# A change to a kernel

A Trainium2 kernel in Tile. Each change is traced through the code before it is run; then its result is given, and at the end why.

## The inputs

From the reference program:

~~~python
D_MODEL = 1024
BATCH = 1
SEQ = 512
DEPTH = 1
MEM_LEN = 256
CONV_W = 512
CONV_WIDTH = 3
ATT_HEADS = 8
ATT_DH = 64
ATT_W = ATT_HEADS * ATT_DH
MOBA_BLOCK = 256
MOBA_TOPK = 3
Q_CHUNK = 16
MEM_HEADS = 4
MEM_DH = 128
MEM_W = MEM_HEADS * MEM_DH
NUM_BUCKETS = 32
MAX_EXACT = NUM_BUCKETS // 2
MAX_DISTANCE = 1024
D_FF = 2816
FFN_CONV_WIDTH = 3
N_BRANCHES = 3
RMS_EPS = 1e-6
NEG = -1e30
IN_SPLITS = [CONV_W, CONV_W, CONV_W, ATT_W, ATT_W, ATT_W, MEM_W, D_MODEL, D_MODEL, D_MODEL]
IN_COLS = sum(IN_SPLITS)
IN_OFFSETS = list(np.cumsum(IN_SPLITS)[:-1])
HG_HEADS = 4
HG_DK = 128
HG_DV = 128
HG_WIDTH = HG_HEADS * HG_DV
SA_HEADS = 4
SA_DH = 64
SA_WIDTH = SA_HEADS * SA_DH
MEM_DH_2 = 64
MEM_WIDTH = MEM_HEADS * MEM_DH_2
MIX_WIDTH = HG_WIDTH + SA_WIDTH + MEM_WIDTH
IDX_HEADS = 8
IDX_DH = 64
TOPK_MAX = 256
N_MEM = 256
D_FF_2 = -(-8 * D_MODEL // (3 * 256)) * 256
CHUNK = 64
Q_BLOCK = 128
EPS = 1e-6
IN_WIDTH = sum(IN_SIZES)
f32 = jnp.float32
def setup_inputs(seed=0):
    out = dict(first_inputs(seed))
    for name, value in second_inputs(seed + 1).items():
        if name != "x":
            out[name + "_2"] = value
    return out
def setup_inputs(seed=0):
    import zlib
    import numpy as np
    out = dict(_drawn_inputs(seed))
    spreads = {}
    factors = {'g_mem': 7.573,
     'b_gate': 8.0,
     'ffn_conv_b': 5.857,
     'norm_mix_2': 6.531,
     'norm_mem_2': 41.967,
     'norm_ffn_2': 16.492,
     'hg_out_gain_2': 21.643,
     'sa_q_gain_2': 141.559,
     'sa_k_gain_2': 97.483,
     'mem_q_gain_2': 37.76,
     'mem_k_gain_2': 46.289}
    for name, (base, spread) in spreads.items():
        noise = np.random.default_rng([zlib.crc32(name.encode()), seed]).standard_normal(out[name].shape)
        drawn = base * np.exp(spread * noise) if base else spread * noise
        out[name] = __import__('jax').numpy.asarray(drawn.astype(out[name].dtype))
    for name, factor in factors.items():
        out[name] = (out[name] * factor).astype(out[name].dtype)
    return out
~~~

## The kernel

This version passes the check below. Parts that the changes do not touch are left out, as marked.

~~~python
import math
from contextlib import ExitStack
import numpy as np
import concourse.bass as bass
import concourse.tile as tile
from concourse import mybir
F32 = mybir.dt.float32
F32R = mybir.dt.float32r
U32 = mybir.dt.uint32
AF = mybir.ActivationFunctionType
ALU = mybir.AluOpType
AX = mybir.AxisListType
P = 128
S = 512
D = 1024
NT = S // P
KD = D // P
# ... lines 18 to 22 left out
LEVELS = (16, 8, 4, 2, 1, 0)
# ... lines 24 to 30 left out
class Program:
    AHEAD = {"w": 2, "hold": 4, "res": 6}
    def __init__(self, load, slots=4):
        self.load, self.slots = load, slots
        self.jobs, self.bg, self.held, self.on_pool = [], {}, 0, False
    def job(self, fn, tiles=(), kind="w", step=True, prefetch=True):
        self.jobs.append((fn, [(t, kind, self.on_pool) for t in tiles], step, prefetch))
    def ctl(self, fn, prefetch=True):
        self.job(fn, step=False, prefetch=prefetch)
    def start(self, name, gen, rate=1.0):
        def f():
            assert name not in self.bg, name
            self.bg[name] = [gen(), rate, 0.0]
        self.ctl(f)
    def drain(self, name):
        def f():
            while name in self.bg:
                self.advance(name)
        self.ctl(f)
    def advance(self, name):
        try:
            next(self.bg[name][0])
        except StopIteration:
            del self.bg[name]
    def run(self):
        flat = [t for job in self.jobs for t in job[1]]
        got, first = [], 0
        for fn, tiles, step, prefetch in self.jobs:
            end = first + len(tiles)
            while prefetch and len(got) < len(flat):
                src, kind, on_pool = flat[len(got)]
                n = len(got)
                if n >= end and (n >= end + self.AHEAD[kind] or (kind != "res" and self.held >= self.slots)):
                    break
                got.append(self.load(src, kind == "res", on_pool))
                self.held += kind != "res"
            parts = fn(*got[first:end])
            if parts is not None:
                for _ in parts:
# ... lines 70 to 74 left out
            if step:
                self.tick()
    def tick(self):
        for name in list(self.bg):
            b = self.bg[name]
            b[2] += b[1]
            while name in self.bg and b[2] >= 1.0:
                b[2] -= 1.0
                self.advance(name)
def chain(*gens):
    def f():
        for g in gens:
            yield from g()
    return f
def body(tc, ctx, io):
    nc = tc.nc
    v_, a_, g_, pe = nc.vector, nc.scalar, nc.gpsimd, nc.tensor
    mm = pe.matmul
    pool = lambda name, bufs, **kw: ctx.enter_context(tc.tile_pool(name=name, bufs=bufs, reuse_waits="tile", **kw))
    cst = ctx.enter_context(tc.tile_pool(name="cst", bufs=1))
    rawp, wp, sp, tp, smp = pool("rawp", 3), pool("wp", 8), pool("sp", 35), pool("tp", 6), pool("smp", 24)
    psp = pool("psp", 8, space=bass.MemoryType.PSUM)
    drp = ctx.enter_context(tc.tile_pool(name="drp", bufs=1, space=bass.MemoryType.DRAM))
    ctx.enter_context(tc.manual_schedule())
    uid = [0]
    def nm(s):
        uid[0] += 1
        return f"{s}{uid[0]}"
    def slot(shape, dt=F32):
        return sp.tile(shape, dt, tag="s", name=nm("s"))
    def tmp():
        return tp.tile([P, 512], F32, tag="t", name=nm("t"))
    def small(n):
        return smp.tile([P, 16], F32, tag="sm", name=nm("m"))[:, :n]
    def bank():
        return psp.tile([P, 512], F32, tag="ps", name=nm("p"))
    def passes(out, sh, sl, mh, ml, start, stop):
        mm(out, sh, mh, start=start, stop=False)
        mm(out, sh, ml, start=False, stop=False)
        mm(out, sl, mh, start=False, stop=stop)
    def sub_lo(out, x, hi):
        v_.tensor_tensor(out=out, in0=x, in1=hi.bitcast(F32), op=ALU.subtract)
    def pool_scale(out, x, s=1.0):
        g_.tensor_scalar(out, x, s, 0.0, op0=ALU.mult, op1=ALU.add)
    def load_split(src, resident, on_pool):
        n = src.shape[-1]
        raw = rawp.tile([P, 1024], F32, tag="raw", name=nm("r"))[:, :n]
        nc.sync.dma_start(raw, src)
        if resident:
            hi, lo = slot([P, 1024], F32R), slot([P, 1024], F32R)
        else:
            hi = wp.tile([P, 1024], F32R, tag="w", name=nm("wh"))
            lo = wp.tile([P, 1024], F32R, tag="w", name=nm("wl"))
        a_.copy(hi[:, :n], raw)
        (g_ if on_pool else v_).tensor_tensor(out=lo[:, :n], in0=raw, in1=hi[:, :n].bitcast(F32), op=ALU.subtract)
        return hi, lo
    pr = Program(load_split)
    ident = cst.tile([P, P], F32, name="ident")
    vecs = cst.tile([P, NV], F32, name="vecs")
    hbg = cst.tile([P, 24], F32, name="hbg")
    gsc = cst.tile([P, 2], F32, name="gsc")
    negh = cst.tile([P, 16], F32, name="negh")
    one = cst.tile([P, 1], F32, name="one")
    causal = cst.tile([P, P], F32, name="causal")
    lmask = cst.tile([P, len(LEVELS), 32], F32, name="lmask")
    def vcol(c):
        return vecs[:, c:c + 1]
    def load_gain(name):
        t = slot([P, D])
        nc.sync.dma_start(t, io[name].to_broadcast([P, D]))
        return t
    def rsqrt_small(n, parts, scale, post=None):
        ms, rs = small(n), small(n)
        if len(parts) == 2:
            g_.tensor_scalar(ms, parts[0], parts[1], EPS, op0=ALU.add, op1=ALU.add)
        else:
            g_.tensor_scalar(ms, parts[0], scale, EPS, op0=ALU.mult, op1=ALU.add)
        g_.tensor_tensor(out=rs, in0=ms, in1=negh[:, :n], op=ALU.pow)
        if post is not None:
            r2 = small(n)
            pool_scale(r2, rs, post)
            rs = r2
        return rs
    def ssq(x, scale):
        acc = small(1)
        a_.activation(tmp(), x, AF.Square, scale=scale, accum_out=acc)
        return acc
    class Act:
# ... lines 163 to 173 left out
        def put_pair(self, j, t, ps, gain=None):
            self.alloc(j)
            cols = slice(t * P, (t + 1) * P)
            hi, lo = self.h[j][:, :, cols], self.l[j][:, :, cols]
            if gain is None:
                a_.copy(hi, ps)
                sub_lo(lo, ps, hi)
            else:
                a_.activation(hi, ps, AF.Copy, scale=gain)
                v_.scalar_tensor_tensor(lo, ps, gain, hi.bitcast(F32), op0=ALU.mult, op1=ALU.subtract)
# ... lines 184 to 186 left out
    class Chunks:
        def __init__(self):
            self.c = {}
        def put(self, k, x, on_pool=False):
            s = slot([P, 2, 512], F32R)
            self.c[k] = s
            if on_pool:
                pool_scale(s[:, 0, :], x)
            else:
                a_.copy(s[:, 0, :], x)
# ... lines 197 to 201 left out
    def transposes(srcs):
        ps = bank()
# ... lines 204 to 209 left out
    def norm_y(x, sq, gain):
        rs = rsqrt_small(1, sq, 1.0)
        y = slot([P, D])
        for hf in range(2):
            c = slice(hf * 512, hf * 512 + 512)
            v_.scalar_tensor_tensor(y[:, c], x[:, c], rs, gain[:, c], op0=ALU.mult, op1=ALU.mult)
# ... lines 216 to 224 left out
    def gemm_T(w, x, out, nk=KD, cols=(0, 512)):
        hi, lo = w
        c0, c1 = cols
        for k in range(nk):
            s = slice(k * P, (k + 1) * P)
            passes(out[:, c0:c1], hi[:, s], lo[:, s], x.hi(k)[:, c0:c1], x.lo(k)[:, c0:c1], k == 0, k == nk - 1)
            if k % 2 and k < nk - 1:
                yield
    def chunk(src, x, use, **kw):
        def f(w):
            o = bank()
            yield from gemm_T(w, x(), o, **kw)
            use(o)
        pr.job(f, [src])
    def head_chunks(srcs, x, uses, before):
        outs, ws = [], []
        def f(hf, n):
            def g(*w):
                if hf == n == 0:
                    outs.extend(bank() for _ in srcs)
                    ws.extend(w)
                for _ in gemm_T(ws[n], x(), outs[n], cols=(hf * 256, hf * 256 + 256)):
                    pass
                if hf:
                    pr.held -= 1
                    uses[n](outs[n])
            return g
        for hf in range(2):
            for n in range(len(srcs)):
                if (hf, n) in before:
                    pr.ctl(before[hf, n])
                pr.job(f(hf, n), srcs if hf == n == 0 else [], kind="hold")
    def tile_pass(out, x, k, t, w, kk, start, stop, n=512):
        hi, lo = w
        c = slice(t * P, (t + 1) * P)
        s = slice(kk * n, kk * n + n)
        passes(out[:, :n], x.hi(k)[:, c], x.lo(k)[:, c], hi[:, s], lo[:, s], start, stop)
    def gemm_N(srcs, x, use, nt=NT):
        outs = []
        n = len(srcs)
        def f(kp):
            def g(w):
                if kp == 0:
                    outs.extend(bank() for _ in range(nt))
                for kk in range(2):
                    i = 2 * kp + kk
                    for t in range(nt):
                        tile_pass(outs[t], x(), i, t, w, kk, i == 0, i == 2 * n - 1)
                        if (kk * nt + t) % 2 and kk * nt + t < 2 * nt - 1:
                            yield
                if kp == n - 1:
                    for t in range(nt):
                        use(t, outs[t])
                    outs.clear()
# ... lines 279 to 285 stand in the diff
            def g(w):
                if kp == 0:
                    outs.clear()
                    outs.extend(bank() for _ in range(NT))
                for kk in range(2):
# ... lines 291 to 301 stand in the diff
        def last(t):
            def g(*w):
                if t == 0:
                    ws.extend(w)
                    if res == npair:
                        outs.clear()
                        outs.extend(bank() for _ in range(NT))
                for n, wt in enumerate(ws):
                    for kk in range(2):
                        i = 2 * (npair - res + n) + kk
                        tile_pass(outs[t], x(), korder[i], t, wt, kk, i == 0, i == 2 * npair - 1)
                if late is not None and t >= 2:
                    late(t - 2)
                epi1(t, outs[t])
            return g
        for t in range(NT):
            pr.job(last(t), [src(1, kp) for kp in range(npair - res, npair)] if t == 0 else [], kind="res")
    xs, ys, st = {}, {}, {}
    nc.scalar.dma_start(ident, io["c_ident"])
    for t in range(NT):
        xs[t] = slot([P, D])
        nc.sync.dma_start(xs[t], io["x"][t * P:(t + 1) * P, :])
        if t == 0:
            gain = slot([P, D])
            nc.scalar.dma_start(gain, io["g_pre_mix"].to_broadcast([P, D]))
    g_.memset(negh, -0.5)
    g_.memset(one, 1.0)
    st["h"] = Act(KD)
    H = lambda: st["h"]
    def first_norm(t):
        sq = [ssq(xs[t][:, i * 512:i * 512 + 512], 1 / 32) for i in range(2)]
        ys[t] = norm_y(xs[t], sq, gain)
    def late_T(t):
        norm_T(ys.pop(t), put_h(st["h"], t))
    def start_consts():
# ... lines 337 to 342 left out
        nc.scalar.dma_start(lmask, io["c_lmask"])
        pool_scale(hbg, vecs[:, V_BG:V_BG + 24], 0.5)
        pool_scale(gsc[:, 0:1], vcol(V_SQ), 0.125)
        pool_scale(gsc[:, 1:2], vcol(V_MQ), 0.125)
    def before(t):
        def f():
            late_T(t)
            if t + 1 < NT:
# ... lines 351 to 353 left out
    def bias_rows():
        oneh = slot([33, 640])
        nc.scalar.dma_start(oneh, io["c_onehot"])
        rb = cst.tile([33, 8], F32, name="rb")
        g_.memset(rb[32:33, :], 1.0)
        nc.scalar.dma_start(rb[0:32, :], io["rel_bias"])
        yield
        rrow = slot([8, 640])
        for c0, c1 in ((0, 512), (512, 640)):
            ps = bank()
            mm(ps[:8, :c1 - c0], rb, oneh[:, c0:c1], start=True, stop=True)
            v_.tensor_copy(rrow[:, c0:c1], ps[:8, :c1 - c0])
        nc.scalar.dma_start(rdram, rrow[:, None, :].to_broadcast([8, P, 640]))
    def toeplitz(hd):
        t = tmp()
        base = rdram[hd]
        nc.scalar.dma_start(t, bass.AP(tensor=base.tensor, offset=base.offset + P - 1, ap=[[639, P], [1, 512]]))
        return t
    def stack_q(dst, s, ps, scale=1.0):
        r, o = slice(64 * s, 64 * s + 64), slice(64 - 64 * s, 128 - 64 * s)
        a_.activation(dst[r], ps[r], AF.Copy, scale=scale)
        v_.scalar_tensor_tensor(dst[o], ps[r], scale, dst[r].bitcast(F32), op0=ALU.mult, op1=ALU.subtract)
    def stack_k(dh, dl, s, ps):
        r, o = slice(64 * s, 64 * s + 64), slice(64 - 64 * s, 128 - 64 * s)
        a_.copy(dh[r], ps[r])
        a_.copy(dh[o], ps[r])
        for d in (r, o):
            v_.tensor_tensor(out=dl[d], in0=ps[r], in1=dh[r].bitcast(F32), op=ALU.subtract)
    def stacked(out, q, kh, kl):
        mm(out, q, kh, start=True, stop=False)
        mm(out, q, kl, start=False, stop=True)
# ... lines 385 to 430 left out
        ps = bank()
# ... lines 432 to 437 left out
        for score, _, _, _ in heads:
# ... lines 439 to 468 left out
        ps = bank()
# ... lines 470 to 473 left out
    class MemT:
# ... lines 475 to 477 left out
        def build(self):
# ... lines 479 to 486 left out
            for t in range(2):
                sq = [ssq(xm[t][:, i * 512:i * 512 + 512], 1 / 32) for i in range(2)]
# ... lines 489 to 491 left out
            for t in range(2):
                def put(b, ps):
                    if b not in self.h:
                        self.h[b], self.l[b] = slot([P, 4, 256], F32R), slot([P, 4, 256], F32R)
                    src = ps.rearrange("p (k t) -> p k t", k=4)
# ... lines 497 to 563 left out
    pr.drain("bias")
# ... lines 565 to 592 left out
    def gate(br, m, use):
        def f(ps):
            th = tmp()
# ... lines 596 to 604 left out
            v_.scalar_tensor_tensor(mg[m // 2][:, m % 2, :], st.pop("th"), 1.0, ps, op0=ALU.add, op1=ALU.mult)
# ... lines 606 to 609 left out
            v_.scalar_tensor_tensor(z, st.pop("th"), 1.0, ps, op0=ALU.add, op1=ALU.mult)
# ... lines 611 to 626 left out
    pr.drain("memT")
    pr.drain("moba")
# ... lines 629 to 636 left out
    pr.drain("mem")
    for m in range(KD):
        gate(2, m, use_bc(m, True))
    def post_norm(gpost, gpre, half):
        d = {}
        def setup():
            d["sq"] = cst.tile([P, NT], F32, name=nm("sqA"))
            d["hn"] = Act(KD)
        def epi0(t, ps):
# ... lines 646 to 652 left out
        def epi1(t, ps):
            sqB = small(1)
            a_.activation(tmp(), ps, AF.Square, scale=half / 32, accum_out=sqB)
            rs = rsqrt_small(1, [d["sq"][:, t:t + 1], sqB], 1.0, post=None if half == 1.0 else half)
            sq = []
# ... lines 658 to 661 left out
                v_.scalar_tensor_tensor(z, f, rs, d["post"][:, c], op0=ALU.mult, op1=ALU.mult)
                g_.tensor_tensor(out=x, in0=x, in1=z, op=ALU.add)
                sq.append(ssq(x, 1 / 32))
            ys[t] = norm_y(xs[t], sq, d["pre"])
        def late(t):
            norm_T(ys.pop(t), put_h(d["hn"], t))
        def swap():
            st["h"] = d["hn"]
        return epi0, epi1, late, swap
    def next_head(late, srcs, uses, after=None):
        hooks = {(0, 0): late[1], (0, 2): lambda: late[0](2), (0, 3): lambda: late[0](3)}
        if after is not None:
            hooks[1, 1] = after
        head_chunks(srcs, H, uses, hooks)
    e0, e1, late, swap = post_norm("g_post_mix", "g_pre_ffn", 0.5)
    gemm_out(lambda hf, j: io["w_out"][hf * 4 + j], 4, lambda: merged, e0, e1, late=late)
    act1 = Chunks()
    ff = {}
    def ffn_conv(c, ps):
        u = tmp()
        a_.activation(u, ps, AF.Identity, scale=vcol(V_FCW + 2 * 2 * NFF + c), bias=vcol(V_FCB + c))
        v_.scalar_tensor_tensor(u[:, 1:], ps[:, :511], vcol(V_FCW + 2 * NFF + c), u[:, 1:], op0=ALU.mult, op1=ALU.add)
        v_.scalar_tensor_tensor(u[:, 2:], ps[:, :510], vcol(V_FCW + c), u[:, 2:], op0=ALU.mult, op1=ALU.add)
# ... lines 685 to 690 left out
    def use_up_g(j):
        def f(ps):
            ug, ua = ffn_conv(NFF + j, ps), ff.pop(j)
            v_.tensor_tensor(out=ua, in0=ua, in1=ug, op=ALU.mult)
# ... lines 695 to 697 left out
    next_head((late, swap), [W[0], W[NFF], W[1], W[NFF + 1]], [use_up_a(0), use_up_g(0), use_up_a(1), use_up_g(1)])
# ... lines 699 to 702 left out
    gemm_out(lambda hf, j: io["w_down"][hf * 11 + j], 11, lambda: act1, e0, e1, late=late2)
    iq, ik, sel_ = {}, {}, {}
    iw = cst.tile([P, NT, 8], F32, name="iw")
# ... lines 706 to 711 left out
    def use_ikw(ps):
        ik["k"] = slot([P, 2, 512], F32R)
        stack_k(ik["k"][:, 0, :], ik["k"][:, 1, :], 0, ps)
        wT = tmp()
        a_.activation(wT[64:72, :], ps[64:72, :], AF.Copy, scale=8 ** -0.5 * 64 ** -0.5)
        pt = bank()
        for t in range(1, NT):
            pe.transpose(pt[:, t * 8:t * 8 + 8], wT[64:72, t * P:(t + 1) * P], ident[64:72, 64:72])
        a_.copy(iw[:, 1:, :], pt[:, 8:32].rearrange("p (t e) -> p t e", e=8))
# ... lines 721 to 724 left out
    def index_scores(i):
        def g():
            n = (i + 1) * P
            sc = sel(i)
            for c in range(4):
                pss = []
                for s in range(2):
                    ps = bank()
                    stacked(ps[:, :n], iq[c][:, s, i * P:(i + 1) * P], ik["k"][:, 0, :n], ik["k"][:, 1, :n])
                    pss.append(ps)
                for s in range(2):
                    rl = tmp()[:, :n]
                    a_.activation(rl, pss[s][:, :n], AF.Relu)
                    w = iw[:, i, 2 * c + s:2 * c + s + 1]
                    if c == 0 and s == 0:
                        v_.tensor_scalar(sc, rl, w, None, op0=ALU.mult)
                    else:
                        v_.scalar_tensor_tensor(sc, rl, w, sc, op0=ALU.mult, op1=ALU.add)
                yield
            v_.tensor_tensor(out=sc[:, i * P:n], in0=sc[:, i * P:n], in1=causal, op=ALU.add)
        return g
    def top_keys(i):
        def g():
            sc = sel(i)
            m8 = small(8)
# ... lines 750 to 757 stand in the diff
        v_.tensor_copy(sel(0), causal)
        yield
    W = io["w_iq"]
    def park():
        xdram = drp.tile([NT, P, D], F32, name="xdram")
        st["xd"] = xdram
        for t in range(NT):
            nc.scalar.dma_start(xdram[t], xs.pop(t))
# ... lines 766 to 772 stand in the diff
        a_.activation(sqr, ps[:, :n * 64], AF.Square)
        ms = small(n)
        v_.tensor_reduce(ms, sqr.rearrange("p (h d) -> p h d", d=64), axis=AX.X, op=ALU.add)
        rs = rsqrt_small(n, [ms], 1 / 64)
        y = slot([P, D])
        x = ps[:, :n * 64].rearrange("p (h d) -> p h d", d=64)
        if nq:
            v_.tensor_tensor(out=y[:, :nq * 64].rearrange("p (h d) -> p h d", d=64), in0=x[:, :nq, :],
                             in1=rs[:, :nq, None].to_broadcast([P, nq, 64]), op=ALU.mult)
        if nk:
            sh = [P, nk, 2, 64]
            v_.tensor_tensor(out=y[:, nq * 64:(nq + 2 * nk) * 64].rearrange("p (h e d) -> p h e d", e=2, d=64),
                             in0=x[:, nq:, None, :].to_broadcast(sh),
                             in1=rs[:, nq:, None, None].to_broadcast(sh), op=ALU.mult)
        return y
    def stack_qT(dst, y, gain):
        ps = transposes([y[:, i * 64:(i + 1) * 64] for i in range(4)])[:64].rearrange("p (h t) -> p h t", t=P)
        for c, d in enumerate(dst):
            x = ps[:, 2 * c:2 * c + 2, :]
            a_.activation(d[:64], x, AF.Copy, scale=gain[:64])
            v_.scalar_tensor_tensor(d[64:], x, gain[:64], d[:64].bitcast(F32), op0=ALU.mult, op1=ALU.subtract)
    def stack_kT(dh, dl, y, gain):
        ps = transposes([y[:, i * P:(i + 1) * P] for i in range(4)])
        ps = ps.rearrange("p (h t) -> p h t", t=P)
        for c, (d, l) in enumerate(zip(dh, dl)):
            x = ps[:, 2 * c:2 * c + 2, :]
            a_.activation(d, x, AF.Copy, scale=gain)
            v_.scalar_tensor_tensor(l, x, gain, d.bitcast(F32), op0=ALU.mult, op1=ALU.subtract)
    memT2 = MemT("mem_2", "norm_mem_2")
    m2, sa = {}, {}
    yq = {}
    def use_mkv2(t, ps):
        if t == 0:
            m2["v"] = slot([P, 2, 256])
        a_.copy(m2["v"][:, t, :], ps[:, 256:512])
        yq["mk", t] = head_norm(ps, 0, 4)
    def fin_mkv2():
        m2["kh"], m2["kl"] = Heads(256), Heads(256)
        for t in range(2):
            stack_kT(m2["kh"].tile(t), m2["kl"].tile(t), yq.pop(("mk", t)), vcol(V_MK))
        yield
    class Heads:
        def __init__(self, n=512):
            self.s = [slot([P, 2, n], F32R) for _ in range(2)]
        def tile(self, t):
            return [x[:, :, t * P:(t + 1) * P] for x in self.s]
        def head(self, hd):
            return self.s[hd // 2][:, hd % 2, :]
    def use_mqsv(t, ps):
        if t == 0:
            sa["v"] = slot([P, 4, 256])
        a_.copy(sa["v"][:, t, :], ps[:, 256:512])
        yq["mq", t] = head_norm(ps, 4, 0)
    def fin_mq():
        m2["q"] = Heads()
        for t in range(NT):
            stack_qT(m2["q"].tile(t), yq.pop(("mq", t)), gsc[:, 1:2])
            if t % 2:
                yield
    mixed = Act(KD)
    def mem2_pair(c):
        def g():
            hs = []
            for s in range(2):
                hd = 2 * c + s
                def score(t, o, hd=hd):
                    stacked(o, m2["q"].head(hd)[:, t * P:(t + 1) * P], m2["kh"].head(hd), m2["kl"].head(hd))
                hs.append((score, lambda j, hd=hd: m2["v"][:, j, hd * 64:(hd + 1) * 64], 64 * s, 64))
            yield from mem_heads(hs, 1.0, lambda ps: mixed.put(6 + c, ps))
        return g
    pr.start("memT2", memT2.build)
    gemm_N([io["w_mqsv"][j] for j in range(4)], H, use_mqsv)
# ... lines 845 to 852 stand in the diff
                hg["z"] = slot([P, 2, 512])
            a_.copy(hg["z"][:, c % 2, :], ps)
            if c % 2:
                e = slot([P, 2, 512])
                a_.activation(e, hg["z"], AF.Abs)
                a_.activation(e, e, AF.Exp, scale=-1.0)
                a_.activation(e, e, AF.Ln, bias=one)
                hg["e"] = e
        return f
    def use_hq(c):
# ... lines 863 to 869 stand in the diff
                v_.scalar_tensor_tensor(lf, z, 0.0, e, op0=ALU.min, op1=ALU.subtract)
                v_.scalar_tensor_tensor(e, z, 0.0, e, op0=ALU.max, op1=ALU.add)
                a_.activation(k, e, AF.Exp, scale=-1.0)
                m64 = tmp()
                nc.scalar.dma_start(m64, io["c_m64"])
                for i in range(2):
# ... lines 876 to 990 stand in the diff
        sa["q"], sa["kh"], sa["kl"] = Heads(), Heads(), Heads()
        for t in range(NT):
            y = yq.pop(("sq", t))
            stack_qT(sa["q"].tile(t), y[:, 0:256], gsc[:, 0:1])
            stack_kT(sa["kh"].tile(t), sa["kl"].tile(t), y[:, 256:768], vcol(V_SK))
            yield
    for c in (0, 1):
# ... lines 998 to 1004 stand in the diff
        chunk(io["w_hf"][c], H, use_hf(c))
    for c in (2, 3):
        chunk(io["w_hq"][c], H, use_hq(c))
    hi_, gS = {}, {}
    def use_hi(t, ps):
        if t % 2 == 0:
            hi_[t // 2] = slot([P, 2, 512])
        a_.copy(hi_[t // 2][:, t % 2, :], ps)
# ... lines 1013 to 1019 stand in the diff
                return tuple(sa[n].head(2 * c + s) for n in ("q", "kh", "kl"))
# ... lines 1021 to 1029 stand in the diff
        for hd in range(4):
            j, i2 = hd // 2, hd % 2
            o = ps[:, hd * P:(hd + 1) * P]
            ops = []
            if t >= 2:
                for s in range(2):
                    ops.append((hg["o256"][j][:, i2, s, (t - 2) * P:(t - 1) * P], s))
            if t % 2 == 1:
                ops.append((hg["o128"][:, hd, t // 2, :], t - 1))
            ops.append((hg["ATd"][j][:, i2, t, :], t))
            for n, (l, s) in enumerate(ops):
                mm(o, l, hi_[s // 2][:, s % 2, hd * P:(hd + 1) * P], start=(n == 0), stop=(n == len(ops) - 1))
        sqr = tmp()
# ... lines 1043 to 1049 stand in the diff
        g_.tensor_tensor(out=y, in0=y, in1=gS[t // 2][:, t % 2, :], op=ALU.mult)
        return y
    def hgrn_outT(t, y):
        pt = transposes([y[:, i * P:(i + 1) * P] for i in range(4)])
        for jj in range(2):
# ... lines 1055 to 1081 stand in the diff
            if hf == 0 and t == 0:
                d2["hn"], d2["g"] = Act(KD), load_gain("norm_ffn_2")
                d2["sq"] = cst.tile([P, NT, 2], F32, name="sqs")
            x = xs[t][:, hf * 512:hf * 512 + 512]
            v_.tensor_tensor(out=x, in0=ps, in1=x, op=ALU.add)
            a_.activation(tmp(), x, AF.Square, scale=1 / 32, accum_out=d2["sq"][:, t, hf:hf + 1])
            if hf == 1:
                ys[t] = norm_y(xs[t], [d2["sq"][:, t, 0:1], d2["sq"][:, t, 1:2]], d2["g"])
        return f
    def late3(t):
        norm_T(ys.pop(t), put_h(d2["hn"], t))
    def swap3():
        st["h"] = d2["hn"]
    def reload():
        for i in range(NT):
            xs[i] = slot([P, D])
# ... lines 1098 to 1104 stand in the diff
            ff[j] = tmp()
            a_.activation(ff[j], ps, AF.Silu)
        return f
    def use_f_b(j):
        def f(ps):
            u = ff.pop(j)
            v_.tensor_tensor(out=u, in0=ps, in1=u, op=ALU.mult)
            act2.put(j, u, True)
        return f
    W = io["w_ffn_in_2"]
    next_head((late3, swap3), [W[0], W[NFF], W[1], W[NFF + 1]], [use_f_a(0), use_f_b(0), use_f_a(1), use_f_b(1)])
    for j in range(2, NFF):
        chunk(W[j], H, use_f_a(j))
        chunk(W[NFF + j], H, use_f_b(j))
    def out_epi(hf):
        def f(t, ps):
            c = slice(hf * 512, hf * 512 + 512)
            x = xs[t][:, c]
            v_.tensor_tensor(out=x, in0=ps, in1=x, op=ALU.add)
            nc.scalar.dma_start(io["out"][t * P:(t + 1) * P, c], x)
        return f
    gemm_out(lambda hf, j: io["w_ffn_out_2"][hf * 11 + j], 11, lambda: act2, out_epi(0), out_epi(1))
    pr.run()
# ... lines 1128 to 1130 left out
def _pack_n(w, perm=None):
    k, m = w.shape
    a = w.reshape(k // P, P, m // 512, 512)
    if perm is not None:
# ... lines 1135 to 1144 left out
def _constants():
# ... lines 1146 to 1161 left out
    lm = np.zeros((P, len(LEVELS), 32), np.float32)
    for n, lv in enumerate(LEVELS):
# ... lines 1164 to 1171 left out
    io = _constants()
# ... lines 1173 to 1177 left out
        io[n] = np.ascontiguousarray(a[n].reshape(1, D))
# ... lines 1179 to 1185 left out
        io[n] = _pack_t(a[n][0])
# ... lines 1187 to 1215 left out
    io = {n: nc.dram_tensor(n, a.shape, mybir.dt.from_np(a.dtype), kind="ExternalInput").ap()
          for n, a in arrays.items()}
# ... lines 1218 to 1223 left out
~~~

## The check

Each version is built for the chip and then run in the instruction-level simulator with its race detector on. The run must end, and the outputs must be finite and agree with the reference within bounds. A version can fail by a data race, a semaphore race, a deadlock, NaN or inf, wrong values, a read of memory that it has not written, or a refusal by the build. The simulator fills memory that was never written with NaN and refuses most reads of bytes that still belong to an earlier tile. Tile gives a tile its slot at its first write; tiles of one tag take their slots in the order in which the code first writes them, while other ready work may be reordered; a deadlock over slots is found when the kernel is built. The race detector takes semaphore waits and drains, with what follows from them, as order. Queue order serves between TensorE's matmuls and transposes, except in the row-tile case below; on another engine it does not order a compute instruction's write after an earlier compute instruction's read, whatever the distance. It also counts as data races, when nothing orders them, two engines on one PSUM bank and 32-partition quadrant, reads included; two matmuls from different row tiles of one tiling mode into one bank and quadrant; and two Pool instructions in which different Q7 cores both read or both write the same 16 partitions, the cores being counted from each operand's start partition. A wait on an engine's compute instruction covers its earlier compute instructions. Most reads of SBUF or PSUM bytes last written under another tensor's name are refused, padding included.

## Change 1, to the kernel above

~~~diff
--- before.py
+++ after.py
@@ -279,7 +279,7 @@
             return g
         for kp in range(n):
             pr.job(f(kp), [srcs[kp]])
-    def gemm_out(src, npair, x, epi0, epi1, res=4, korder=None, late=None):
+    def gemm_out(src, npair, x, epi0, epi1, res=4, korder=None, late=None, need={}):
         korder = korder or list(range(2 * npair))
         outs, ws = [], []
         def stream(hf, kp, n):
@@ -291,11 +291,15 @@
                     i = 2 * kp + kk
                     for t in range(NT):
                         tile_pass(outs[t], x(), korder[i], t, w, kk, i == 0, i == 2 * npair - 1)
+                        if t % 2 and kk + t < NT:
+                            yield
                 if hf == 0 and kp == npair - 1:
                     for t in range(NT):
                         epi0(t, outs[t])
             return g
         for kp in range(npair):
+            for name in need.get(kp, ()):
+                pr.drain(name)
             pr.job(stream(0, kp, npair), [src(0, kp)])
         for kp in range(npair - res):
             pr.job(stream(1, kp, npair), [src(1, kp)])
@@ -750,8 +754,7 @@
             for r in range(16):
                 v_.max(m8, sc)
                 v_.match_replace(sc, m8, sc, -BIG)
-                if r % 2:
-                    yield
+                yield
             v_.tensor_scalar(sc, sc, -BIG, NEG, op0=ALU.not_equal, op1=ALU.mult)
         return g
     def sel0():
@@ -766,7 +769,7 @@
     next_head((late2, swap2), [W[c] for c in range(4)], [use_iq(c) for c in range(4)], park)
     chunk(io["w_ikw"], H, use_ikw)
     pr.start("idx", chain(sel0, index_scores(3), index_scores(2), index_scores(1), top_keys(3), top_keys(2),
-                          top_keys(1)), 0.5)
+                          top_keys(1)), 0.75)
     def head_norm(ps, nq, nk):
         n = nq + nk
         sqr = tmp()[:, :n * 64]
@@ -845,8 +848,12 @@
     pr.drain("memT2")
     pr.start("fin", fin_mq)
     gemm_N([io["w_mkv2"][j] for j in range(4)], lambda: memT2, use_mkv2, nt=2)
-    pr.start("mem2", chain(fin_mkv2, mem2_pair(0), mem2_pair(1)), 0.5)
+    pr.start("mem2", chain(fin_mkv2, mem2_pair(0), mem2_pair(1)), 0.35)
     hg = {}
+    def silu2(out, ps):
+        th = tmp()
+        a_.activation(th, ps, AF.Tanh, scale=0.5)
+        v_.scalar_tensor_tensor(out, th, 1.0, ps, op0=ALU.add, op1=ALU.mult)
     def use_hf(c):
         def f(ps):
             if c % 2 == 0:
@@ -863,7 +870,7 @@
         def f(ps):
             if c % 2 == 0:
                 hg["q"] = slot([P, 2, 512])
-            a_.activation(hg["q"][:, c % 2, :], ps, AF.Silu)
+            silu2(hg["q"][:, c % 2, :], ps)
             if c % 2:
                 z, e = hg.pop("z"), hg.pop("e")
                 lf, k, b = (slot([P, 2, 512]) for _ in range(3))
@@ -876,115 +883,124 @@
                     v_.tensor_tensor_scan(b[:, i, :], m64, lf[:, i, :], 0.0, ALU.mult, ALU.add)
                 g_.tensor_tensor(out=e, in0=b, in1=e, op=ALU.add)
                 hg["pair", c // 2] = (b, e, k, hg.pop("q"))
-        return f
+                hgrn_offsets(c // 2)
+        return f
+    HB = 4
     def hgrn_setup():
         hg["ATd"] = [slot([P, 2, 4, P]) for _ in range(2)]
+        hg["QK"] = [slot([P, 2, 512]) for _ in range(HB)]
+        for x in hg["ATd"] + hg["QK"]:
+            g_.memset(x, 0.0)
+            yield
         hg["o128"] = slot([P, 4, 2, P])
         hg["o256"] = [slot([P, 2, 2, 256]) for _ in range(2)]
-        hg["QK"] = [slot([P, 2, 512]) for _ in range(2)]
-        for x in hg["ATd"] + hg["QK"]:
-            g_.memset(x, 0.0)
-        yield
-    hoff = cst.tile([P, 16], F32, name="hoff")
-    def hgrn_head(hd):
-        def gen():
-            j, i2 = hd // 2, hd % 2
-            while ("pair", j) not in hg:
+    def hgrn_offsets(j):
+        tot = hg["pair", j][0].rearrange("p i (c t) -> p i c t", t=64)[:, :, :, 63]
+        off = cst.tile([P, 4, 2, 4], F32, name=nm("hoff"))
+        G128, G256, F128, F256 = (off[:, x] for x in range(4))
+        add = lambda o, x, y: g_.tensor_tensor(out=o, in0=x, in1=y, op=ALU.add)
+        g_.memset(off, 0.0)
+        pool_scale(G128[:, :, 1::2], tot[:, :, 1::4])
+        add(G128[:, :, 0::2], tot[:, :, 0::4], tot[:, :, 1::4])
+        pool_scale(G256[:, :, 3:4], tot[:, :, 3:4])
+        for x in (2, 1, 0):
+            add(G256[:, :, x:x + 1], tot[:, :, x:x + 1], G256[:, :, x + 1:x + 2])
+        pool_scale(F128[:, :, 1::2], tot[:, :, 2::4])
+        pool_scale(F256[:, :, 1:2], tot[:, :, 4:5])
+        for x in (2, 3):
+            add(F256[:, :, x:x + 1], F256[:, :, x - 1:x], tot[:, :, 3 + x:4 + x])
+        hg["off", j] = (G128, G256, F128, F256)
+    def hgrn_operands(hd, m, buf):
+        j, i2 = hd // 2, hd % 2
+        b, c, k, sq = (x[:, i2, :] for x in hg["pair", j])
+        if m == 0:
+            return sq, k
+        G128, G256, F128, F256 = (x[:, i2, :] for x in hg["off", j])
+        blk = lambda x: x.rearrange("p (n h m) -> p n h m", h=2, m=m)
+        Q, K = buf[:, 0, :], buf[:, 1, :]
+        qo, ke = blk(Q)[:, :, 1, :], blk(K)[:, :, 0, :]
+        bo, ce, so = blk(b)[:, :, 1, :], blk(c)[:, :, 0, :], blk(sq)[:, :, 1, :]
+        if m >= 128:
+            G = (G128 if m == 128 else G256).rearrange("p (n c) -> p n c", c=m // 64)
+            Fo = (F128 if m == 128 else F256).rearrange("p (n c) -> p n c", c=m // 64)
+            for x in range(256 // m):
+                r4 = lambda y: y[:, x, :].rearrange("p (c t) -> p c t", t=64)
+                sh = [P, m // 64, 64]
+                g_.tensor_tensor(out=r4(qo), in0=r4(bo), in1=Fo[:, x, :, None].to_broadcast(sh), op=ALU.add)
+                g_.tensor_tensor(out=r4(ke), in0=G[:, x, :, None].to_broadcast(sh), in1=r4(ce), op=ALU.subtract)
+            a_.activation(qo, qo, AF.Exp)
+        else:
+            ref = blk(b)[:, :, 0, m - 1:m].to_broadcast([P, 256 // m, m])
+            if m == 64:
+                a_.activation(qo, bo, AF.Exp)
+            else:
+                g_.tensor_tensor(out=qo, in0=bo, in1=ref, op=ALU.subtract)
+                a_.activation(qo, qo, AF.Exp)
+            if m > 1:
+                g_.tensor_tensor(out=ke, in0=ref, in1=ce, op=ALU.subtract)
+        if m > 1:
+            a_.activation(ke, ke, AF.Exp)
+        else:
+            K = k
+        v_.tensor_tensor(out=qo, in0=qo, in1=so, op=ALU.mult)
+        return Q, K
+    def hgrn_products(hd, m, Q, K):
+        j, i2 = hd // 2, hd % 2
+        ATd, o128, o256 = hg["ATd"][j], hg["o128"], hg["o256"][j]
+        ps = bank()
+        if m == 256:
+            for x in range(2):
+                mm(ps[:, x * 256:(x + 1) * 256], K[:, x * P:(x + 1) * P], Q[:, 256:512], start=True, stop=True)
+            a_.copy(o256[:, i2, :, :], ps.rearrange("p (s t) -> p s t", s=2))
+        elif m == 128:
+            for x in range(2):
+                mm(ps[:, x * P:(x + 1) * P], K[:, 2 * x * P:2 * x * P + P],
+                   Q[:, 2 * x * P + P:2 * x * P + 2 * P], start=True, stop=True)
+            a_.copy(o128[:, hd, :, :], ps[:, 0:256].rearrange("p (s t) -> p s t", s=2))
+        elif m == 64:
+            for t in range(NT):
+                mm(ps[:64, t * 64:t * 64 + 64], K[:, t * P:t * P + 64], Q[:, t * P + 64:t * P + P],
+                   start=True, stop=True)
+            a_.copy(ATd[:64, i2, :, 64:P], ps[:64, 0:256].rearrange("p (t c) -> p t c", c=64))
+        elif m == 32:
+            for t in range(NT):
+                for y in range(2):
+                    o = t * P + y * 64
+                    mm(ps[64 * y:64 * y + 32, t * 32:t * 32 + 32], K[:, o:o + 32], Q[:, o + 32:o + 64],
+                       start=True, stop=True)
+            for y in range(2):
+                a_.copy(ATd[64 * y:64 * y + 32, i2, :, 64 * y + 32:64 * y + 64],
+                        ps[64 * y:64 * y + 32, 0:P].rearrange("p (t c) -> p t c", c=32))
+        else:
+            for t in range(NT):
+                for y in range(4):
+                    o = t * P + y * 32
+                    mm(ps[32 * y:32 * y + 32, t * 32:t * 32 + 32], K[:, o:o + 32], Q[:, o:o + 32],
+                       start=True, stop=True, tile_position=(0, 32 * y))
+            if m == LEVELS[0]:
+                hg["acc"] = tmp()[:, :P].rearrange("p (t c) -> p t c", c=32)
+                g_.memset(hg["acc"], 0.0)
+            msk = lmask[:, LEVELS.index(m), None, :].bitcast(U32).to_broadcast([P, NT, 32])
+            v_.copy_predicated(hg["acc"], msk, ps[:, 0:P].rearrange("p (t c) -> p t c", c=32))
+            if m == 0:
+                for y in range(4):
+                    r = slice(32 * y, 32 * y + 32)
+                    pool_scale(ATd[r, i2, :, r], hg["acc"][r])
+    def hgrn_levels():
+        yield from hgrn_setup()
+        todo, n = [], 0
+        for hd in range(4):
+            while ("off", hd // 2) not in hg:
                 yield
-            b, c, k, sq = (x[:, i2, :] for x in hg["pair", j])
-            ATd, o128, o256 = hg["ATd"][j], hg["o128"], hg["o256"][j]
-            tot = b.rearrange("p (c t) -> p c t", t=64)[:, :, 63]
-            G128, G256, F128, F256 = (hoff[:, 4 * x:4 * x + 4] for x in range(4))
-            add = lambda o, x, y: g_.tensor_tensor(out=o, in0=x, in1=y, op=ALU.add)
-            g_.memset(hoff, 0.0)
-            pool_scale(G128[:, 1::2], tot[:, 1::4])
-            add(G128[:, 0::2], tot[:, 0::4], tot[:, 1::4])
-            pool_scale(G256[:, 3:4], tot[:, 3:4])
-            for x in (2, 1, 0):
-                add(G256[:, x:x + 1], tot[:, x:x + 1], G256[:, x + 1:x + 2])
-            pool_scale(F128[:, 1::2], tot[:, 2::4])
-            pool_scale(F256[:, 1:2], tot[:, 4:5])
-            for x in (2, 3):
-                add(F256[:, x:x + 1], F256[:, x - 1:x], tot[:, 3 + x:4 + x])
-            acc = tmp()[:, :P].rearrange("p (t c) -> p t c", c=32)
-            g_.memset(acc, 0.0)
-            def operands(m, buf):
-                if m == 0:
-                    return sq, k
-                blk = lambda x: x.rearrange("p (n h m) -> p n h m", h=2, m=m)
-                Q, K = buf[:, 0, :], buf[:, 1, :]
-                qo, ke = blk(Q)[:, :, 1, :], blk(K)[:, :, 0, :]
-                bo, ce, so = blk(b)[:, :, 1, :], blk(c)[:, :, 0, :], blk(sq)[:, :, 1, :]
-                if m >= 128:
-                    G = (G128 if m == 128 else G256).rearrange("p (n c) -> p n c", c=m // 64)
-                    Fo = (F128 if m == 128 else F256).rearrange("p (n c) -> p n c", c=m // 64)
-                    for x in range(256 // m):
-                        r4 = lambda y: y[:, x, :].rearrange("p (c t) -> p c t", t=64)
-                        sh = [P, m // 64, 64]
-                        g_.tensor_tensor(out=r4(ke), in0=G[:, x, :, None].to_broadcast(sh), in1=r4(ce), op=ALU.subtract)
-                        v_.tensor_tensor(out=r4(qo), in0=r4(bo), in1=Fo[:, x, :, None].to_broadcast(sh), op=ALU.add)
-                    a_.activation(qo, qo, AF.Exp)
-                else:
-                    ref = blk(b)[:, :, 0, m - 1:m].to_broadcast([P, 256 // m, m])
-                    if m > 1:
-                        g_.tensor_tensor(out=ke, in0=ref, in1=ce, op=ALU.subtract)
-                    if m == 64:
-                        a_.activation(qo, bo, AF.Exp)
-                    else:
-                        v_.tensor_tensor(out=qo, in0=bo, in1=ref, op=ALU.subtract)
-                        a_.activation(qo, qo, AF.Exp)
-                if m > 1:
-                    a_.activation(ke, ke, AF.Exp)
-                else:
-                    K = k
-                v_.tensor_tensor(out=qo, in0=qo, in1=so, op=ALU.mult)
-                return Q, K
-            def products(m, Q, K):
-                ps = bank()
-                if m == 256:
-                    for x in range(2):
-                        mm(ps[:, x * 256:(x + 1) * 256], K[:, x * P:(x + 1) * P], Q[:, 256:512], start=True, stop=True)
-                    a_.copy(o256[:, i2, :, :], ps.rearrange("p (s t) -> p s t", s=2))
-                elif m == 128:
-                    for x in range(2):
-                        mm(ps[:, x * P:(x + 1) * P], K[:, 2 * x * P:2 * x * P + P],
-                           Q[:, 2 * x * P + P:2 * x * P + 2 * P], start=True, stop=True)
-                    a_.copy(o128[:, hd, :, :], ps[:, 0:256].rearrange("p (s t) -> p s t", s=2))
-                elif m == 64:
-                    for t in range(NT):
-                        mm(ps[:64, t * 64:t * 64 + 64], K[:, t * P:t * P + 64], Q[:, t * P + 64:t * P + P],
-                           start=True, stop=True)
-                    a_.copy(ATd[:64, i2, :, 64:P], ps[:64, 0:256].rearrange("p (t c) -> p t c", c=64))
-                elif m == 32:
-                    for t in range(NT):
-                        for y in range(2):
-                            o = t * P + y * 64
-                            mm(ps[64 * y:64 * y + 32, t * 32:t * 32 + 32], K[:, o:o + 32], Q[:, o + 32:o + 64],
-                               start=True, stop=True)
-                    for y in range(2):
-                        a_.copy(ATd[64 * y:64 * y + 32, i2, :, 64 * y + 32:64 * y + 64],
-                                ps[64 * y:64 * y + 32, 0:P].rearrange("p (t c) -> p t c", c=32))
-                else:
-                    for t in range(NT):
-                        for y in range(4):
-                            o = t * P + y * 32
-                            mm(ps[32 * y:32 * y + 32, t * 32:t * 32 + 32], K[:, o:o + 32], Q[:, o:o + 32],
-                               start=True, stop=True, tile_position=(0, 32 * y))
-                    msk = lmask[:, LEVELS.index(m), None, :].bitcast(U32).to_broadcast([P, NT, 32])
-                    v_.copy_predicated(acc, msk, ps[:, 0:P].rearrange("p (t c) -> p t c", c=32))
-            prev = None
-            for n, m in enumerate((256, 128, 64, 32, 16, 8, 4, 2, 1, 0)):
-                ops = operands(m, hg["QK"][n % 2])
-                if prev is not None:
-                    products(*prev)
-                prev = (m, *ops)
+            for m in (256, 128, 64, 32, 16, 8, 4, 2, 1, 0):
+                todo.append((hd, m, *hgrn_operands(hd, m, hg["QK"][n % HB])))
+                n += m > 0
+                if len(todo) == HB:
+                    hgrn_products(*todo.pop(0))
                 yield
-            products(*prev)
+        for x in todo:
+            hgrn_products(*x)
             yield
-            for y in range(4):
-                r = slice(32 * y, 32 * y + 32)
-                pool_scale(ATd[r, i2, :, r], acc[r])
-        return gen
     def use_sqk(t, ps):
         yq["sq", t] = head_norm(ps, 4, 4)
     def fin_sqk():
@@ -998,7 +1014,7 @@
         chunk(io["w_hf"][c], H, use_hf(c))
     for c in (0, 1):
         chunk(io["w_hq"][c], H, use_hq(c))
-    pr.start("hgrn", chain(hgrn_setup, *(hgrn_head(hd) for hd in range(4))), 0.9)
+    pr.start("hgrn", hgrn_levels, 0.75)
     gemm_N([io["w_sqk"][j] for j in range(4)], H, use_sqk)
     pr.start("fin", fin_sqk)
     for c in (2, 3):
@@ -1013,7 +1029,7 @@
     def use_hg(t, ps):
         if t % 2 == 0:
             gS[t // 2] = slot([P, 2, 512])
-        a_.activation(gS[t // 2][:, t % 2, :], ps, AF.Silu)
+        silu2(gS[t // 2][:, t % 2, :], ps)
     def sa_pair(c):
         def g():
             def ops(s):
@@ -1021,9 +1037,10 @@
             yield from causal_pair(ops, lambda s, j: sa["v"][:, j, (2 * c + s) * 64:(2 * c + s) * 64 + 64],
                                    lambda s, i: sel(i), lambda ps: mixed.put(4 + c, ps))
         return g
+    pr.drain("idx")
+    pr.start("sa0", sa_pair(0), 0.5)
+    pr.start("sa1", sa_pair(1), 0.5)
     gemm_N([io["w_hi"][j] for j in range(4)], H, use_hi)
-    pr.drain("idx")
-    pr.start("sa", chain(sa_pair(0), sa_pair(1)), 1.0)
     gemm_N([io["w_hg"][j] for j in range(4)], H, use_hg)
     def hgrn_out(t):
         ps = bank()
@@ -1043,7 +1060,7 @@
         a_.activation(sqr, ps, AF.Square)
         ms = small(4)
         v_.tensor_reduce(ms, sqr.rearrange("p (h d) -> p h d", d=P), axis=AX.X, op=ALU.add)
-        rs = rsqrt_small(4, [ms], 1 / P)
+        rs = rsqrt_small(4, [ms], 0.25 / P, post=0.25)
         y = slot([P, 512])
         v_.tensor_tensor(out=y.rearrange("p (h d) -> p h d", d=P), in0=ps.rearrange("p (h d) -> p h d", d=P),
                          in1=rs[:, :, None].to_broadcast([P, 4, P]), op=ALU.mult)
@@ -1055,27 +1072,18 @@
             mixed.put_pair(jj, t, pt[:, jj * 256:(jj + 1) * 256].rearrange("p (k t) -> p k t", k=2), gain=vcol(V_HG))
     def hgrn_tail():
         y = {}
-        for t in range(NT):
+        for n, t in enumerate((3, 2, 1, 0)):
             y[t] = hgrn_out(t)
             yield
-            if t >= 1:
-                hgrn_outT(t - 1, y.pop(t - 1))
+            if n >= 2:
+                hgrn_outT(t + 2, y.pop(t + 2))
         yield
-        hgrn_outT(NT - 1, y.pop(NT - 1))
+        hgrn_outT(1, y.pop(1))
         yield
-    def interleave():
-        gens = [hgrn_tail()]
-        while gens or "sa" in pr.bg:
-            for g in list(gens):
-                try:
-                    next(g)
-                except StopIteration:
-                    gens.remove(g)
-            if "sa" in pr.bg:
-                pr.advance("sa")
+        hgrn_outT(0, y.pop(0))
     pr.drain("mem2")
     pr.drain("hgrn")
-    pr.ctl(interleave)
+    pr.start("tail", hgrn_tail, 1.0)
     d2 = {}
     def res_epi(hf):
         def f(t, ps):
@@ -1098,7 +1106,8 @@
             nc.sync.dma_start(xs[i], st["xd"][i])
     pr.ctl(reload)
     korder = [6, 7, 0, 1, 2, 3, 4, 5]
-    gemm_out(lambda hf, j: io["w_out_2"][hf * 4 + j], 4, lambda: mixed, res_epi(0), res_epi(1), korder=korder, late=late3)
+    gemm_out(lambda hf, j: io["w_out_2"][hf * 4 + j], 4, lambda: mixed, res_epi(0), res_epi(1), korder=korder, late=late3,
+             need={1: ("tail",), 3: ("sa0", "sa1")})
     act2 = Chunks()
     def use_f_a(j):
         def f(ps):
~~~

### Trace

1. The hunks in order.
 - `gemm_out`: gains `need`, drains before a stream job, and a yield inside the second-half stream pattern. It holds four `ps` banks.
 - `top_keys`: a yield every round. `idx` rate goes from 0.5 to 0.75, `mem2` from 0.5 to 0.35.
 - `silu2`: one `tmp()`, Tanh, then a Vector product, used for `hg["q"]` and `gS`.
 - `hgrn_offsets`: two `cst` tiles [P,4,2,4] replace one [P,16].
 - `hgrn_setup`: `QK` goes from 2 to 4 slots of tag "s", with a yield per memset.
 - `hgrn_levels`: a queue of depth `HB = 4`, rate 0.75; some Vector subtracts and adds move to Pool.
 - `drain("idx")` moves before `w_hi`; `sa0` and `sa1` run separately.
 - RMS scale is 0.25/P with post 0.25.
 - `hgrn_tail` runs in order 3,2,1,0 in the background of `gemm_out`, so `reload` now precedes its end.

2. Is the doubled SiLU scaled back? `(tanh(x/2)+1)*x` is 2·silu. The doubled q makes the output 2·o, with sum of squares 4·Σ. `0.25/P` restores the mean before `EPS`. Then y is 2·normed, times 2·gate, times post 0.25, which is exact. `scalar_tensor_tensor(out, th, 1.0, ps)` has one PSUM input, as Vector requires.

3. Offsets. `tot` is [P,2,8]. `tot[:, :, 1::4]` gives chunks 1 and 5 into `G128[:, :, 1::2]`, two each. `G128[:,0::2]` takes 0+1 and 4+5. `F128[1::2]` takes 2 and 6. `F256` runs 4, 4+5, 4+5+6 for x=1,2,3. These are the same values as before, for both heads, and `memset(off, 0.0)` writes the rest first. Pool operands are all in SBUF.

4. Can a `QK` buffer be overwritten before its products? `n` counts only m>0. Before an append the queue holds at most 3 entries, so entry n-4 has been popped. For m=0 nothing is written to a buffer. At m ≤ 16 stale columns enter the matmuls, but they are finite (memset or older values) and `lmask` excludes them.

5. `hg["acc"]` is made at the m=16 products and last read at the m=0 products. Heads pop in order, so the next head's m=16 follows. That lifetime is shorter than the removed one.

6. PSUM: `hgrn_products` takes a bank and evacuates it in the same step. The m ≤ 16 form writes column tiles of row tile 0 only, as before. The new yield condition `t % 2 and kk + t < NT` fires at (0,1),(0,3),(1,1), three per job.

7. Do the 35 slots of tag "s" still suffice? Ticks are needed. The lines in `run` after `for _ in parts:` are left out; one tick per yielded part is the reading that gives the yields a purpose. A chunk yields at k=1,3,5 and ticks at its end: 4. A four-tile `gemm_N` job also gives 4, so 16 for a call; `nt=2` gives 8.
 From the start of `idx`: `w_mqsv` ends at 16, `w_mkv2` at 24, chunks hf/hq 0,1 at 40, where `hgrn` starts. `w_sqk` ends at 56, chunks 2,3 at 72.

8. At `use_hq(3)`, before the last tick of that job, 31 ticks have passed since the start of `hgrn`. At 0.75 that is 23 steps. Six are the setup memsets, so 17 operand steps are done: head 0's ten and seven of head 1 (256 to 4). Levels 2, 1 and 0 of head 1 still read pair 0, so its `b`, `e`, `k`, `q` are live: 4 slots.
 In the earlier version, 27 steps at 0.9 put both heads (1+11+11=23) behind it and pair 0 was free.

9. The other live slots at that point:
 - `H`: four pairs, hi and lo: 8.
 - `sel`: widths 128+256+384+512=1280 floats, at least 2 slots if they are of this tag; the lines are left out.
 - `ATd` 2, `QK` 4, `o128` 1, `o256[0]` 1: 8. `o256[1]` is unwritten.
 - `sa["v"]` 1, and `Heads()` for q, kh, kl 6: 7.
 - `mixed` pair 3 hi/lo from `mem2`: 2.
 The sum with pair 0 is 8+2+8+7+2+4=31, supposing `mem2` is over. If it is not, `m2` adds up to 7.

10. `use_hq(3)` itself: z, e and q make 34; `lf` makes 35. z dies at `v_.scalar_tensor_tensor(e, z, ...)`, then `k` takes its place: 35. `b` is first written by `tensor_tensor_scan(b[:, i, :], m64, lf...)` while `lf` is still read: 36 against 35.

11. Could some release come from another engine meanwhile? The scan would hold Vector. Pool's next instruction, `g_.tensor_tensor(out=e, in0=b, in1=e)`, needs the scan. Pair 0's `b` is last read by Pool's subtraction at m=1, later on the same Pool queue. The releases lie behind the blocked write, so a cycle closes.

12. Does slower `mem2` widen it? At `use_sqk(3)`, about tick 55, live slots are H 8, sel 2, `sa["v"]` 1, pair 0 4, hgrn 8, mixed up to 2, y 4: 29. With `m2` still at 7 it is 36. At 0.35, `mem2` has made at most 10 steps (at most 15 before). The yield count of `mem_heads` is left out. With `fin_sqk` adding 6, an unfinished `mem2` could overflow.

13. Later: `reload` adds 4 `xs` slots while `ATd`, `o128`, `o256`, `hi_`, `gS` (9) and at most `mixed` (8) live: 21, plus tail y's (about 2). This is not decisive. The tail is drained before kp=1, and `korder` starts with pair 3 (6,7), then needs pair 0 at kp=1, which the drain supplies. Chunks 4,5 come at kp=3, behind the `sa0`, `sa1` drains.

14. Weighing. Numerics, buffer rotation and operand rules close. The slot budget does not: two more `QK` slots, a slower `hgrn` that keeps pair 0 alive into `use_hq(3)`, and a slower `mem2`. The count of 36 rests on one tick per part and on `sel` being in this pool, so some doubt stays. The forecast is a deadlock over tag "s" slots, found when the kernel is built.

Verdict before the run: it deadlocks (chance of passing: 35 in 100).

### Result

The version deadlocked.

~~~text
DeadlockException: Deadlock detected!
Tile r1608_9046 (needed by I-9047, InstDMACopy from kernel.py::122) is waiting for a slot of tag 'raw' of pool 'rawp' (bufs=3); all of that tag's slots are held by r1534_8606, r1570_8760, r1590_8916.
Tile p1562_8677 (needed by I-8678, InstMatmult from kernel.py::387) is waiting for a slot of tag 'ps' of pool 'psp' (bufs=8); all of that tag's slots are held by p1532_8571, p1537_8612, p1538_8613, p1539_8614, p1540_8615, p1541_8631, p1551_8658, p1552_8661.
Tile s1529_8543 (needed by I-8549, InstTensorScalarPtr from kernel.py::883) is waiting for a slot of tag 's' of pool 'sp' (bufs=35); all of that tag's slots are held by s1148_6505, s1149_6506, s1150_6509, s1151_6510, s1153_6518, s1154_6519, s1155_6522, s1156_6523, s1220_6960, s1221_6968, s1293_7245, s1376_7586, s1388_7655, s1399_7713, s1400_7714, s1414_7776, s1415_7777, s1416_7778, s1417_7779, s1418_7780, s1419_7781, s1424_7818, s1425_7819, s1443_7925, s1444_7926, s1482_8108, s1483_8109, s1484_8110, s1485_8111, s1486_8112, s1487_8113, s1509_8360, s1517_8461, s1527_8541, s1528_8542.
If the tiles on a line above must be live at the same time, raise bufs= for their tag or give some of them another tag.
  line 1228, in kernel: with tile.TileContext(nc) as tc:
~~~

## Trying a fix

Steps 8 to 10 found it. `s1529` is `b`; `s1527`, `s1528` are `lf`, `k`; pair 0 likely holds `s1376`, `s1388`, `s1399`, `s1400`. The slower rate set it off. A repair must finish pair 0 before `use_hq(3)`; a third `QK` buffer also leaves room for `sa0`, `sa1`.

~~~diff
--- before.py
+++ after.py
@@ -886,5 +886,5 @@
                 hgrn_offsets(c // 2)
         return f
-    HB = 4
+    HB = 3
     def hgrn_setup():
         hg["ATd"] = [slot([P, 2, 4, P]) for _ in range(2)]
@@ -992,4 +992,6 @@
         for hd in range(4):
             while ("off", hd // 2) not in hg:
+                if todo:
+                    hgrn_products(*todo.pop(0))
                 yield
             for m in (256, 128, 64, 32, 16, 8, 4, 2, 1, 0):
@@ -1015,5 +1017,5 @@
     for c in (0, 1):
         chunk(io["w_hq"][c], H, use_hq(c))
-    pr.start("hgrn", hgrn_levels, 0.75)
+    pr.start("hgrn", hgrn_levels, 0.9)
     gemm_N([io["w_sqk"][j] for j in range(4)], H, use_sqk)
     pr.start("fin", fin_sqk)
~~~

By `use_hq(3)`, 27 steps cover five memsets, twenty operand steps and two waiting steps that issue the last two products. Pair 0 is then dead, so the 36 slots become 31 of 35. The buffer rotation stays safe, since at most two entries wait before an append. The risk lies later: `w_hi` now overlaps `sa0` and `sa1`, near 33 slots plus whatever `causal_pair` takes, and both pairs share eight banks. Chance of passing: 60 in 100.

The patched version passed the check.

The run confirms that the build completes and the check passes, so the later overlap of `w_hi` with `sa0` and `sa1` fits too; it was not run on a chip. The patch cures the fault but gives up one buffer of the ring and the 0.75 rate. "The slower rate set it off" is half of it: two more `QK` slots were needed too. "Must finish pair 0" is too strong: `HB = 3` alone lowers 36 to 34. The 27 steps of the try rest, like step 7, on the left-out lines of `run`. No hunk was tested alone.

## Why change 1 failed

The rule, from the message and the check's text, is that tiles of one tag that live together need a slot each, and, under `tc.manual_schedule()` as in this kernel, a release coded behind the blocked write on the same queues cannot supply one. Before the change a `QK` ring of two and a rate of 0.9 protected these lines: head 1 had finished with pair 0 before the scan asked for its slot.

On a chip. The build stops while the instructions are being ordered, so no program exists and nothing reaches a chip.

The trace in hindsight. The forecast was right. Steps 8 to 11 decided it, and "36 against 35" recounts correctly. One false step is this. Step 1 puts the new yield "inside the second-half stream pattern", but `stream` serves both halves, `stream(0, kp, npair)` and `stream(1, kp, npair)`.

The first result supports the tick reading of step 7, which rested on left-out lines, and the guess of 2 `sel` slots in step 9. The held names fit a `mem2` finished by `use_hq(3)`, and the build got past `use_sqk(3)`, so the conditional 36 of step 12 did not stop it. The later moment of step 13 was not reached in that run; the patched version got through it.

To carry over. When a change deepens a buffer ring in a shared tag or slows the background work that frees older tiles, count the live slots at each later first write, with the ticks run by hand. Check whether the releases stand behind that write.
